# A change to a kernel

A Trainium2 kernel in raw Bass. Each change is traced through the code before it is run; then its result is given, and at the end why.

## The inputs

From the reference program:

~~~python
D_MODEL = 1024
BATCH = 1
SEQ = 512
DEPTH = 1
HEAD_DIM = 64
N_HEADS_MOBA = 8
N_HEADS_SWA = 8
N_KV_SWA = 2
N_HEADS = N_HEADS_MOBA + N_HEADS_SWA
MIX_WIDTH = N_HEADS * HEAD_DIM
W_MOBA = N_HEADS_MOBA * HEAD_DIM
W_SWA = N_HEADS_SWA * HEAD_DIM
W_SWA_KV = N_KV_SWA * HEAD_DIM
IN_COLS = 3 * W_MOBA + W_SWA + 2 * W_SWA_KV
IN_SPLITS = [W_MOBA, 2 * W_MOBA, 3 * W_MOBA, 3 * W_MOBA + W_SWA, 3 * W_MOBA + W_SWA + W_SWA_KV]
MOBA_BLOCK = 256
MOBA_TOPK = 3
MOBA_Q_CHUNK = 64
SWA_WINDOW = 128
SWA_BLOCK = 128
NUM_BUCKETS = 32
MAX_DISTANCE = 128
D_FF = 2816
RMS_EPS = 1e-6
FFN_RES_WEIGHT = 0.5
NEG = -1e30
kernel_name = "hymba_moba_swa_macaron_layer"
_drawn_inputs = setup_inputs
def setup_inputs(seed: int = 0) -> dict:
    key = jax.random.key(seed)
    ks = jax.random.split(key, 19)
    f32 = jnp.float32
    def gain(k, n):
        return 1.0 + 0.05 * jax.random.normal(k, (DEPTH, n), f32)
    def dense(k, fan_in, fan_out):
        return jax.random.normal(k, (DEPTH, fan_in, fan_out), f32) * fan_in ** -0.5
    return {
        "x": jax.random.normal(ks[0], (BATCH, SEQ, D_MODEL), f32),
        "ffn1_pre_g": gain(ks[1], D_MODEL),
        "ffn1_w_gate": dense(ks[2], D_MODEL, D_FF),
        "ffn1_w_up": dense(ks[3], D_MODEL, D_FF),
        "ffn1_w_down": dense(ks[4], D_FF, D_MODEL),
        "ffn1_post_g": gain(ks[5], D_MODEL),
        "mix_pre_g": gain(ks[6], D_MODEL),
        "w_in": dense(ks[7], D_MODEL, IN_COLS),
        "rel_bias": 0.5 * jax.random.normal(ks[8], (NUM_BUCKETS, N_HEADS), f32),
        "moba_out_g": gain(ks[9], W_MOBA),
        "swa_sinks": 0.5 * jax.random.normal(ks[10], (DEPTH, N_HEADS_SWA), f32),
        "swa_out_g": gain(ks[11], W_SWA),
        "w_out": dense(ks[12], MIX_WIDTH, D_MODEL),
        "mix_post_g": gain(ks[13], D_MODEL),
        "ffn2_pre_g": gain(ks[14], D_MODEL),
        "ffn2_w_gate": dense(ks[15], D_MODEL, D_FF),
        "ffn2_w_up": dense(ks[16], D_MODEL, D_FF),
        "ffn2_w_down": dense(ks[17], D_FF, D_MODEL),
        "ffn2_post_g": gain(ks[18], D_MODEL),
    }
def setup_inputs(seed=0):
    import zlib
    import numpy as np
    out = dict(_drawn_inputs(seed))
    spreads = {}
    factors = {'swa_sinks': 8.0, 'ffn2_post_g': 3.67}
    for name, (base, spread) in spreads.items():
        noise = np.random.default_rng([zlib.crc32(name.encode()), seed]).standard_normal(out[name].shape)
        drawn = base * np.exp(spread * noise) if base else spread * noise
        out[name] = __import__('jax').numpy.asarray(drawn.astype(out[name].dtype))
    for name, factor in factors.items():
        out[name] = (out[name] * factor).astype(out[name].dtype)
    return out
~~~

## The kernel

This version passes the check below. Parts that the changes do not touch are left out, as marked.

~~~python
import math
from contextlib import ExitStack
import numpy as np
import concourse.bass as bass
from concourse import mybir
ALU = mybir.AluOpType
ACT = mybir.ActivationFunctionType
F32 = mybir.dt.float32
F32R = mybir.dt.float32r
BF16 = mybir.dt.bfloat16
P = 128
D = 1024
T = 512
F = 2816
KD = D // P
NT = T // P
NF = F // P
HD = 64
W_MOBA = 512
W_SWA = 512
BUCKETS = 32
MAX_DISTANCE = 128
WINDOW = 128
EPS = 1e-6
NEG = -1e30
BIG = 3.0e38
SCALE = HD ** -0.5
RING = 4
UP1 = 0
DOWN1 = UP1 + 2 * NF
IN = DOWN1 + NF
OUT = IN + 18
UP2 = OUT + D // P
DOWN2 = UP2 + 2 * NF
PANELS = DOWN2 + NF
LEAD = 2
PAIRS = 4
UNITS = 16
DRAIN = 3
AT_SQUARE, AT_NORMALISE, AT_TURN, AT_SPLIT = (11, 12, 13, 14), (12, 14, 15, 16), (14, 16, 17, 18), (14, 17, 18, 19)
SPLIT_AT = (1, 5, 9, 13)
LAST_SPLIT_AT = (1, 3, 5, 15)
TAB = 640
def bucket_ranges():
    exact = BUCKETS // 2
    def bucket(n):
        if n < exact:
            return n
        large = exact + int(np.float32(np.log(np.float32(n) / np.float32(exact)) / np.float32(math.log(MAX_DISTANCE / exact)))
                            * np.float32(BUCKETS - exact))
        return min(large, BUCKETS - 1)
    of = [bucket(n) for n in range(T)]
    return [(of.index(b), T - of[::-1].index(b)) for b in range(BUCKETS)]
def build(nc, x, ffn1_pre_g, ffn1_w_gate, ffn1_w_up, ffn1_w_down, ffn1_post_g, mix_pre_g, w_in, rel_bias,
# ... lines 55 to 57 left out
    with ctx:
        def sb(name, shape, dt=F32, scope=ctx):
            return scope.enter_context(nc.sbuf_tensor(name, shape, dt))
        def sem(name):
            return ctx.enter_context(nc.semaphore(name))
        ps = ctx.enter_context(nc.psum_tensor("ps", [P, 8, 512], F32))
        xres = sb("xres", [P, NT, D])
        xT_hi = sb("xT_hi", [P, KD, T], F32R)
        xT_lo = sb("xT_lo", [P, KD, T], F32R)
# ... lines 67 to 73 left out
        xn = sb("xn", [P, 2, D])
        tmp = sb("tmp", [P, D])
        junk = sb("junk", [P, 2, D], BF16)
        ident = sb("ident", [P, P])
        expo = sb("expo", [P, 2])
        ssy = sb("ssy", [P, 12])
        msy = sb("msy", [P, 12])
        rsy = sb("rsy", [P, 12])
        ssx = sb("ssx", [P, 12])
        msx = sb("msx", [P, 12])
# ... lines 84 to 91 left out
        with ExitStack() as only_ffn:
            hT = sb("hT", [P, NF, T], F32, only_ffn)
            hs_hi = sb("hs_hi", [P, RING, T], F32R, only_ffn)
            hs_lo = sb("hs_lo", [P, RING, T], F32R, only_ffn)
# ... lines 96 to 111 left out
        PITCH = 24 * TAB
        scratch = nc.dram_tensor("bias_rows", (P * PITCH,), F32, kind="Internal").ap()
        skewed = scratch[P - 1:P - 1 + P * (PITCH - 1)].rearrange("(q r) -> q r", r=PITCH - 1)
        x_loaded = [sem(f"x_loaded{t}") for t in range(NT)]
        gain_a, gain_b, gain_c, gain_d = sem("gain_a"), sem("gain_b"), sem("gain_c"), sem("gain_d")
        small_loaded = sem("small_loaded")
        raw_loaded = [sem(f"raw_loaded{s}") for s in range(RING)]
        hi_ready, lo_ready, panel_used = sem("hi_ready"), sem("lo_ready"), sem("panel_used")
        silu_done, h_done = sem("silu_done"), sem("h_done")
        hs_hi_ready, hs_lo_ready = sem("hs_hi_ready"), sem("hs_lo_ready")
        y_done, ssy_done, rsy_done = sem("y_done"), sem("ssy_done"), sem("rsy_done")
        branch_done, x_ready = sem("branch_done"), sem("x_ready")
        ssx_done, rsx_done, xn_ready = sem("ssx_done"), sem("rsx_done"), sem("xn_ready")
        xT_in_psum, xT_hi_ready, xT_lo_ready = sem("xT_in_psum"), sem("xT_hi_ready"), sem("xT_lo_ready")
        const_ready, pool_step, ident_ready = sem("const_ready"), sem("pool_step"), sem("ident_ready")
        ms_done = sem("ms_done")
        rows_ready, rows_stored = sem("rows_ready"), sem("rows_stored")
        nsink_ready = sem("nsink_ready")
        ks_ready, vs_ready, vT_ready, turned_values = sem("ks_ready"), sem("vs_ready"), sem("vT_ready"), sem("turned_values")
        qs_ready, qm_ready, km_ready, vm_ready = sem("qs_ready"), sem("qm_ready"), sem("km_ready"), sem("vm_ready")
        bias_s_loaded, bias_m_loaded, sink_ready = sem("bias_s_loaded"), sem("bias_m_loaded"), sem("sink_ready")
        scores_done, logits_done, exp_done = sem("scores_done"), sem("logits_done"), sem("exp_done")
        pT_in_psum, pT_by_act, pT_by_dve = sem("pT_in_psum"), sem("pT_by_act"), sem("pT_by_dve")
        pv_done, rinv_done, att_done = sem("pv_done"), sem("rinv_done"), sem("att_done")
        ssa_done, rsa_done, an_ready = sem("ssa_done"), sem("rsa_done"), sem("an_ready")
        aT_in_psum, aT_hi_ready, aT_lo_ready = sem("aT_in_psum"), sem("aT_hi_ready"), sem("aT_lo_ready")
        out_stored = sem("out_stored")
        dve_held = sem("dve_held")
        def bank2(tok):
            return ps[:, 2 * tok:2 * tok + 2, :].rearrange("p b n -> p (b n)")
        def att_cols(h):
            return slice(W_MOBA, D) if h < NT else slice(0, W_MOBA)
        def att_bank(h):
            return 1 if h < NT else 6 + h % 2
        def unit(k):
            win, e, qt = k < 8, k // 4 % 2, k % 4
            return win, e, qt, list(range(max(qt - 1, 0), qt + 1)) if win else list(range(qt + 1))
        def lagging(i, k, lag):
            return (i, k - lag) if k >= lag else (i - 1, k - lag + UNITS)
        def has_lagging(k, lag, first):
            return k - lag < UNITS and (k >= lag or not first)
        def wait_loaded(eng, c, i=0):
            n = c // RING + i + 1
            if c % RING == 0 and c >= IN:
                n = n + (c // RING + i - IN // RING if c < UP2 else UP2 // RING - 1 - IN // RING)
            eng.wait_ge(raw_loaded[c % RING], 16 * n)
        def wait_split(eng, c, i=0):
            eng.wait_ge(hi_ready, c + 4 * i + 1)
            eng.wait_ge(lo_ready, c + 4 * i + 1)
        def stationary_weights(c):
            return [w[:, c % RING, :].rearrange("p (k f) -> p k f", f=P) for w in (w_hi, w_lo)]
        block = ctx.enter_context(nc.Block())
        def hold_here(eng, counter):
            eng.sem_inc(counter, 1)
        @block.sync
        def _(sp):
            def load_x(t):
                sp.dma_start(xres[:, t, :], x[0, t * P:(t + 1) * P, :]).then_inc(x_loaded[t], 16)
            def wait_free(c, i):
                sp.wait_ge(lo_ready, c + 4 * i - RING + 1)
            def column_panel(c, i, w, col, free=True):
                if free:
                    wait_free(c, i)
                sp.dma_start(raw[:, c % RING, :].rearrange("p (k f) -> p k f", f=P),
                             w[0, :, bass.ds(col, P)].rearrange("(k p) f -> p k f", p=P)) \
                    .then_inc(raw_loaded[c % RING], 16)
            def row_panel(c, i, w, row):
                wait_free(c, i)
                parts = 2 if c % RING == 0 and IN <= c < UP2 else 1
                for n in range(parts):
                    cols = slice(n * (D // parts), (n + 1) * (D // parts))
                    sp.dma_start(raw[:, c % RING, cols], w[0, bass.ds(row, P), cols]).then_inc(raw_loaded[c % RING], 16)
            def up_panels(base, w_gate, w_up):
                if base == 0:
                    for j in range(RING):
                        load_x(j)
                        if j % 2 == 0:
                            continue
                        for p in (j - 1, j):
                            column_panel(p, 0, (w_gate, w_up)[p % 2], p // 2 * P, free=False)
                with sp.Fori(1 if base == 0 else 0, NF // 2) as i:
                    for j in range(RING):
                        column_panel(base + j, i, (w_gate, w_up)[j % 2], (2 * i + j // 2) * P)
            def down_panels(base, w):
                for d in range(2):
                    row_panel(base + d, 0, w, d * P)
                with sp.Fori(0, (NF - 2) // RING) as i:
                    for j in range(RING):
                        row_panel(base + 2 + j, i, w, (2 + 4 * i + j) * P)
            up_panels(UP1, ffn1_w_gate, ffn1_w_up)
            down_panels(DOWN1, ffn1_w_down)
            window_q = 3 * W_MOBA
            window_kv = window_q + W_SWA
# ... lines 205 to 215 left out
            for d in range(D // P):
                row_panel(OUT + d, 0, w_out, (d + W_MOBA // P) * P % D)
            up_panels(UP2, ffn2_w_gate, ffn2_w_up)
            down_panels(DOWN2, ffn2_w_down)
            for t in range(NT):
                sp.wait_ge(x_ready, 9 + t)
                sp.dma_start(out[0, t * P:(t + 1) * P, :], xres[:, t, :]).then_inc(out_stored, 16)
            sp.wait_ge(out_stored, 16 * NT)
        @block.gpsimd
        def _(pool):
            def gain(dst, src, done, c0=0, n=D):
                pool.dma_start(dst[:, c0:c0 + n], src.to_broadcast([P, n])).then_inc(done, 16)
# ... lines 228 to 234 left out
            def inverse_rms(ss, ms, rs, done, scale):
                eps = EPS * (4 if scale == 4.0 / D else 1)
                nc.gpsimd.tensor_scalar(ms, ss, scale, eps, ALU.mult, ALU.add).then_inc(ms_done, 1)
                n_ms[0] += 1
                pool.wait_ge(ms_done, n_ms[0])
                nc.gpsimd.tensor_tensor(rs, ms, expo[:, 0:ms.shape[1]], ALU.pow).then_inc(done, 1)
            def pre(n):
                pool.wait_ge(ssx_done, n + 1)
                inverse_rms(ssx[:, n:n + 1], msx[:, n:n + 1], rsx[:, n:n + 1], rsx_done, 1.0 / D)
            def of_att(h):
                pool.wait_ge(ssa_done, h + 1)
                inverse_rms(ssa[:, h:h + 1], msa[:, h:h + 1], rsa[:, h:h + 1], rsa_done, 1.0 / W_MOBA)
            def post(m, scale):
                pool.wait_ge(ssy_done, m + 1)
                inverse_rms(ssy[:, m:m + 1], msy[:, m:m + 1], rsy[:, m:m + 1], rsy_done, scale)
            for t in range(NT):
                pre(t)
# ... lines 252 to 259 left out
            pool.wait_ge(small_loaded, 48)
            nc.gpsimd.tensor_scalar(nsink[:, :], sinks[:, :], -1.0, None, ALU.mult).then_inc(nsink_ready, 1)
            for b, (first, end) in enumerate(bucket_ranges()):
                nc.gpsimd.tensor_copy(rows[:, :, T - end:T - first],
# ... lines 264 to 274 left out
            for t in range(NT):
                post(t, 4.0 / D)
                pre(4 + t)
            pool.wait_ge(branch_done, 4)
            gain(g_b, mix_post_g, gain_b)
            pool.wait_ge(xn_ready, 8)
# ... lines 281 to 283 left out
            def step_operands(i, first):
                if not first:
                    pool.wait_ge(logits_done, 16 * i - 8)
                    pool.wait_ge(exp_done, 16 * i - 8)
# ... lines 288 to 291 left out
                for parity in range(2):
                    nc.gpsimd.tensor_copy(s_win[:, :, parity, 2 * P:2 * P + 1],
                                          nsink[:, :].rearrange("p (e h) -> p e h", e=2)[:, :, bass.ds(i, 1)]) \
                        .then_inc(sink_ready, 1)
                if not first:
                    pool.wait_ge(logits_done, 16 * i)
                pool.dma_start(bias_m[:, :, :], two_rows(i * (2 * TAB), TAB, T)).then_inc(bias_m_loaded, 16)
            def two_rows(offset, pitch, n):
                return skewed[:, bass.ds(offset, 2 * pitch)].rearrange("q (e r) -> q e r", e=2)[:, :, 0:n]
# ... lines 301 to 311 left out
        def _(pe):
            def three_passes(dst, a, b, start, stop):
                nc.tensor.matmul(dst, a[0], b[0], start=start, stop=False)
                nc.tensor.matmul(dst, a[0], b[1], start=False, stop=False)
                return nc.tensor.matmul(dst, a[1], b[0], start=False, stop=stop)
            def columns_product(c, bank, ks=range(KD), tokens=slice(0, T)):
                w = stationary_weights(c)
                for k in ks:
                    last = three_passes(ps[:, bank, tokens], [v[:, k, :] for v in w],
                                        [xT_hi[:, k, tokens], xT_lo[:, k, tokens]], k == 0, k == KD - 1)
                return last
            def first_panels(c, banks, n):
                for half in range(2):
                    pe.wait_ge(xT_hi_ready, 2 * (n + 2 * half + 2))
                    pe.wait_ge(xT_lo_ready, 2 * (n + 2 * half + 2))
                    for j in range(RING):
                        if half == 0:
                            wait_split(pe, c + j)
                        last = columns_product(c + j, banks[j], tokens=slice(T // 2 * half, T // 2 * (half + 1)))
                        if half == 1:
                            last.then_inc(panel_used, 1)
                        elif j in (0, 2):
                            transposes(n + 2 + j // 2)
            def up_tile(base, i, t):
                before = 0 if base == UP1 else NF
                pe.wait_ge(h_done, before + 2 * i + t - 1)
                for side in range(2):
                    wait_split(pe, base + 2 * t + side, i)
                    columns_product(base + 2 * t + side, 2 * side + t).then_inc(panel_used, 1)
            def up(base, n):
                first_panels(base, (0, 2, 1, 3), n)
                with pe.Fori(1, NF // 2) as i:
                    for t in range(2):
                        up_tile(base, i, t)
            def row_products(c, act_hi, act_lo, tok, start, stop, halves=(0, 1)):
                lhs = [act_hi[:, tok * P:(tok + 1) * P], act_lo[:, tok * P:(tok + 1) * P]]
                for half in halves:
                    cols = slice(512 * half, 512 * half + 512)
                    last = three_passes(ps[:, 2 * tok + half, :], lhs,
                                        [w_hi[:, c % RING, cols], w_lo[:, c % RING, cols]], start, stop)
                return last
            def down_panel(base, d, i=0, start=False):
                c = base + d
                wait_split(pe, c, i)
                n = (0 if base == DOWN1 else NF) + d + 4 * i + 1
                pe.wait_ge(hs_hi_ready, n)
                pe.wait_ge(hs_lo_ready, n)
                for tok in (2, 3, 0, 1):
                    if start and tok == 0:
                        pe.wait_ge(h_done, NF if base == DOWN1 else 2 * NF)
                    last = row_products(c, hs_hi[:, d % RING, :], hs_lo[:, d % RING, :], tok, start, False)
                last.then_inc(panel_used, 1)
            def transposes(n):
                tok = n % NT
                pe.wait_ge(xn_ready, n + 1)
                for k in range(KD):
                    last = nc.tensor.transpose(ps[:, 2 * tok + k // 4, k % 4 * P:(k % 4 + 1) * P],
                                               xn[:, n % 2, k * P:(k + 1) * P], ident[:, :])
                last.then_inc(xT_in_psum, 1)
            def last_rows(c0, acts, chain, staged=None):
                for tok in range(NT):
                    for j in range(RING):
                        if tok == 0:
                            wait_split(pe, c0 + j)
                            if staged is not None:
                                pe.wait_ge(hs_hi_ready, staged + j + 1)
                                pe.wait_ge(hs_lo_ready, staged + j + 1)
                        a_hi, a_lo = acts(j)
                        last = row_products(c0 + j, a_hi, a_lo, tok, False, j == RING - 1)
                        if tok == NT - 1:
                            last.then_inc(panel_used, 1)
                        elif j == RING - 1:
                            last.then_inc(y_done, 1)
                        if chain is not None and tok >= 2 and j == 1:
                            transposes(chain + tok - 2)
            def down(base, chain):
                for d in range(2):
                    down_panel(base, d, start=d == 0)
                with pe.Fori(0, (NF - 2) // RING - 1) as i:
                    for j in range(RING):
                        down_panel(base, 2 + j, i)
                d0 = NF - RING
                last_rows(base + d0, lambda j: (hs_hi[:, (d0 + j) % RING, :], hs_lo[:, (d0 + j) % RING, :]), chain,
                          (0 if base == DOWN1 else NF) + d0)
            pe.wait_ge(ident_ready, 1)
            for t in range(2):
                transposes(t)
            up(UP1, 0)
            down(DOWN1, 4)
            def values_to_tokens():
                for tok in range(NT):
                    last = nc.tensor.transpose(ps[:, 1, tok * P:(tok + 1) * P], vT[:, tok * P:(tok + 1) * P], ident[:, :])
                last.then_inc(turned_values, 1)
            def project(i, k, following):
                j = k // 4
                if k == 9:
                    pe.wait_ge(vT_ready, i + 2)
                    values_to_tokens()
# ... lines 410 to 423 left out
                if k % 4 == 3:
                    last.then_inc(panel_used, 1)
            def scores(i, k):
                win, e, qt, kts = unit(k)
                g = UNITS * i + k
                if k == 0:
                    pe.wait_ge(qs_ready, i + 1)
                if k == 1 and isinstance(i, int) and i == 0:
                    pe.wait_ge(qm_ready, 1)
                if k == 8:
                    pe.wait_ge(km_ready, i + 1)
                if k >= 2:
                    pe.wait_ge(logits_done, g - 1)
                elif not isinstance(i, int):
                    pe.wait_ge(logits_done, g - 1)
                elif g >= 2:
# ... lines 440 to 444 left out
            def turn(i, k, first):
                win, e, qt, kts = unit(k)
                g = UNITS * i + k
                pe.wait_ge(exp_done, g + 1)
                if k >= 2 or not first:
                    pe.wait_ge(pT_by_act if k % 2 == 0 else pT_by_dve, 8 * i + k // 2)
                for n in range(len(kts)):
                    last = nc.tensor.transpose(ps[:, 4 + k % 2, n * P:(n + 1) * P], prob[:, k % RING, n * P:(n + 1) * P],
                                               ident[:, :])
                last.then_inc(pT_in_psum, 1)
            def values(i, k, first):
                win, e, qt, kts = unit(k)
                pe.wait_ge(pT_by_act if k % 2 == 0 else pT_by_dve, 8 * i + k // 2 + 1)
                if qt == 0 and (k >= 8 or not first):
                    pe.wait_ge(att_done, 4 * i + k // 4 - 1)
                if k == 8:
                    pe.wait_ge(vm_ready, i + 1)
                v = vs if win else vm
                for n, kt in enumerate(kts):
                    last = nc.tensor.matmul(ps[:, 6 + k // 4 % 2, qt * HD:(qt + 1) * HD], pT[:, k % 2, n * P:(n + 1) * P],
                                            v[:, kt, HD * e:HD * e + HD], start=n == 0, stop=n == len(kts) - 1)
                last.then_inc(pv_done, 1)
# ... lines 467 to 485 left out
            def window_rows(d, tok, halves=(0, 1)):
                k = W_MOBA // P + d
                return row_products(OUT + d, xT_hi[:, k, :], xT_lo[:, k, :], tok, d == 0, False, halves)
            def window_output(k):
                if k in AT_TURN:
                    att_transposes(AT_TURN.index(k))
                if 15 <= k < 15 + RING:
                    d = k - 15
                    if k == 15:
                        pe.wait_ge(km_ready, PAIRS)
                        pe.wait_ge(aT_hi_ready, 1)
                        pe.wait_ge(aT_lo_ready, 1)
                    wait_split(pe, OUT + d)
                    window_rows(d, 0, (0,))
            def attention(i, first, following):
                for k in range(UNITS if following else UNITS + DRAIN):
                    if k < UNITS:
                        scores(i, k)
                    if has_lagging(k, 2, first):
                        turn(*lagging(i, k, 2), first)
                    if has_lagging(k, 3, first):
                        values(*lagging(i, k, 3), first)
                    if k < UNITS:
                        project(i, k, following)
                    if not following:
                        window_output(k)
            attention(0, True, True)
# ... lines 513 to 518 left out
            for d in range(RING):
                for tok in (1, 2):
                    if d == 0 and tok == 1:
                        pe.wait_ge(logits_done, PAIRS * UNITS)
                    elif d == 0:
# ... lines 524 to 527 left out
                    att_transposes(NT + d - 1)
            att_transposes(2 * NT - 1)
            for d in range(RING):
                if d == 0:
                    pe.wait_ge(aT_lo_ready, 2 * NT)
                window_rows(d, 3).then_inc(panel_used, 1)
            last_rows(OUT + RING, lambda j: (xT_hi[:, j, :], xT_lo[:, j, :]), 8)
            up(UP2, 8)
            down(DOWN2, None)
        @block.scalar
        def _(act):
            def split_hi(c, i=0, first=False):
                wait_loaded(act, c, i)
                if not first:
                    act.wait_ge(panel_used, c + 4 * i - RING + 1)
                nc.scalar.activation(w_hi[:, c % RING, :], raw[:, c % RING, :], ACT.Copy).then_inc(hi_ready, 1)
            squares = []
            def square_sum(src, dst, done, count):
                if len(squares) >= 2:
                    act.wait_ge(*squares[-2])
                nc.scalar.activation(junk[:, len(squares) % 2, 0:src.shape[1]], src, ACT.Square, accum_out=dst) \
                    .then_inc(done, 1)
                squares.append((done, count))
            def sum_y(m):
                if m % NT < NT - 1:
                    act.wait_ge(y_done, (NT - 1) * (m // NT) + m % NT + 1)
                else:
                    act.wait_ge(panel_used, (DOWN1 + NF, OUT + D // P, DOWN2 + NF)[m // NT])
                square_sum(bank2(m % NT), ssy[:, m:m + 1], ssy_done, m + 1)
            def sum_x(n, y=None):
                if y is not None:
                    act.wait_ge(x_ready, y + 1)
                square_sum(xres[:, n % NT, :], ssx[:, n:n + 1], ssx_done, n + 1)
            def turned_hi(n):
                tok = n % NT
                act.wait_ge(xT_in_psum, n + 1)
                for b in range(2):
                    nc.scalar.activation(xT_hi[:, 4 * b:4 * b + 4, tok * P:(tok + 1) * P],
                                         ps[:, 2 * tok + b, :].rearrange("p (k t) -> p k t", t=P), ACT.Copy) \
                        .then_inc(xT_hi_ready, 1)
            def silu(base, i, t):
                n = (0 if base == UP1 else NF) + 2 * i + t
                act.wait_ge(panel_used, base + 4 * i + 2 * t + 1)
                if not isinstance(i, int) or base == UP2:
                    act.wait_ge(h_done, n - 1)
                nc.scalar.activation(tmp[:, 512 * t:512 * t + 512], ps[:, t, :], ACT.Silu).then_inc(silu_done, 1)
            def up(base, down_base):
                for t in range(2):
                    split_hi(base + RING + t)
                    silu(base, 0, t)
                for d in range(2):
                    stage_hidden(down_base, d)
                with act.Fori(1, NF // 2) as i:
                    for t in range(2):
                        for side in range(2):
                            split_hi(base + 2 * t + side + LEAD, i)
                        silu(base, i, t)
            def stage_hidden(base, d, i=0):
                if d >= RING or not isinstance(i, int):
                    act.wait_ge(panel_used, base + d + 4 * i - RING + 1)
                act.wait_ge(h_done, (0 if base == DOWN1 else NF) + d + 4 * i + 1)
                nc.scalar.activation(hs_hi[:, d % RING, :], hT[:, bass.ds(d + 4 * i, 1), :].rearrange("p a t -> p (a t)"),
                                     ACT.Copy).then_inc(hs_hi_ready, 1)
            def down(base, chain):
                for d in range(2):
                    split_hi(base + d + LEAD)
                    stage_hidden(base, d + LEAD)
                with act.Fori(0, (NF - 2) // RING - 1) as i:
                    for j in range(RING):
                        split_hi(base + 2 + j + LEAD, i)
                        stage_hidden(base, 2 + j + LEAD, i)
                for d in range(NF - RING, NF - LEAD):
                    split_hi(base + d + LEAD)
                    stage_hidden(base, d + LEAD)
            def norms(m, n, following):
                for t in range(2):
                    sum_y(m + t)
                    sum_x(n + t, m + t)
                turned_hi(n)
                sum_y(m + 2)
                split_hi(following)
                turned_hi(n + 1)
                split_hi(following + 1)
                sum_x(n + 2, m + 2)
                sum_y(m + 3)
                split_hi(following + 2)
                turned_hi(n + 2)
                sum_x(n + 3, m + 3)
                split_hi(following + 3)
                turned_hi(n + 3)
            for t in range(0, NT, 2):
                for u in (t, t + 1):
                    act.wait_ge(x_loaded[u], 16)
                    sum_x(u)
                if t == 2:
                    split_hi(2, first=True)
                    split_hi(3, first=True)
                    turned_hi(2)
                    turned_hi(3)
                else:
                    split_hi(0, first=True)
                    turned_hi(0)
                    turned_hi(1)
                    split_hi(1, first=True)
            up(UP1, DOWN1)
            down(DOWN1, 4)
            norms(0, 4, IN)
            def evacuate(dst, wait, count, ready, bank, scale=1.0):
                act.wait_ge(wait, count)
                nc.scalar.activation(dst, ps[:, bank, :], ACT.Copy, scale=scale).then_inc(ready, 1)
            def project(i, k, following):
                at = SPLIT_AT if following else LAST_SPLIT_AT
                if k in at:
                    split_hi(IN + 4 + LEAD + at.index(k), i)
                if k == 4:
                    evacuate(km[:, :], panel_used, IN + 4 * i + 5, km_ready, 0)
                if k == 10:
                    evacuate(vm[:, :, :].rearrange("p t c -> p (t c)"), turned_values, i + 2, vm_ready, 1)
                if k == 12 and following:
                    evacuate(qs[:, :], panel_used, IN + 4 * i + 7, qs_ready, 0, SCALE)
            def exponent(i, k, first):
                win, e, qt, kts = unit(k)
                g = UNITS * i + k
                act.wait_ge(logits_done, g + 1)
                if k >= RING or not first:
                    act.wait_ge(pT_in_psum, g - RING + 1)
                if k % 4 == 0 and not first:
                    act.wait_ge(att_done, 4 * i + k // 4 - 3)
                if k == 0:
                    act.wait_ge(sink_ready, 3 * (i + 1))
                n = len(kts) * P
                src = s_win[:, e, k % 2, 2 * P - n:2 * P + 1] if win else s_moba[:, k % 2, 0:n]
                nc.scalar.activation(prob[:, k % RING, 0:n + win], src, ACT.Exp, scale=-1.0, bias=nmax[:, k:k + 1],
                                     accum_out=psumrow[:, k:k + 1]).then_inc(exp_done, 1)
            def evacuate_turned(i, k, first):
                if k % 2:
                    return
                n = len(unit(k)[3]) * P
                act.wait_ge(pT_in_psum, UNITS * i + k + 1)
                if k >= 2 or not first:
                    act.wait_ge(pv_done, UNITS * i + k - 1)
                nc.scalar.activation(pT[:, 0, 0:n], ps[:, 4, 0:n], ACT.Copy).then_inc(pT_by_act, 1)
            evacuate(ksT[:, :], panel_used, IN + 1, ks_ready, 0)
            split_hi(IN + 4)
            split_hi(IN + 5)
            evacuate(vs[:, :, :].rearrange("p t c -> p (t c)"), turned_values, 1, vs_ready, 1)
            evacuate(qs[:, :], panel_used, IN + 3, qs_ready, 2, SCALE)
            def sum_att(h):
                square_sum(att[:, h % NT, att_cols(h)], ssa[:, h:h + 1], ssa_done, h + 1)
            def att_hi(h):
                tok, k0 = h % NT, att_cols(h).start // P
                act.wait_ge(aT_in_psum, h + 1)
                nc.scalar.activation(xT_hi[:, k0:k0 + 4, tok * P:(tok + 1) * P],
                                     ps[:, att_bank(h), :].rearrange("p (k t) -> p k t", t=P), ACT.Copy) \
                    .then_inc(aT_hi_ready, 1)
            def window_output(k):
                if k in AT_SQUARE:
                    if k == AT_SQUARE[0]:
                        act.wait_ge(att_done, 4 * PAIRS - 2)
                    sum_att(AT_SQUARE.index(k))
                if k in AT_SPLIT:
                    att_hi(AT_SPLIT.index(k))
            def attention(i, first, following):
                for k in range(UNITS if following else UNITS + DRAIN):
                    if k < UNITS:
                        exponent(i, k, first)
                    if has_lagging(k, 2, first):
                        evacuate_turned(*lagging(i, k, 2), first)
                    if k < UNITS:
                        project(i, k, following)
                    if not following:
                        window_output(k)
            attention(0, True, True)
            with act.Fori(1, PAIRS - 1) as i:
                attention(i, False, True)
            attention(PAIRS - 1, False, False)
            att_hi(NT - 1)
            act.wait_ge(att_done, 4 * PAIRS)
            for t in range(NT):
                sum_att(NT + t)
            for t in range(NT):
                att_hi(NT + t)
            for d in range(RING):
                split_hi(OUT + RING + d)
            norms(4, 8, UP2)
            up(UP2, DOWN2)
            down(DOWN2, None)
            for t in range(NT):
                sum_y(8 + t)
        @block.vector
        def _(dve):
            def split_lo(c, i=0):
                dve.wait_ge(hi_ready, c + 4 * i + 1)
                nc.vector.tensor_tensor(w_lo[:, c % RING, :], raw[:, c % RING, :], w_hi[:, c % RING, :].bitcast(F32),
                                        ALU.subtract).then_inc(lo_ready, 1)
            def branch(m, g):
                dve.wait_ge(rsy_done, m + 1)
                if m % NT:
                    dve.wait_ge(x_ready, m)
                nc.vector.scalar_tensor_tensor(out=tmp[:, :], in0=bank2(m % NT), scalar=rsy[:, m:m + 1], in1=g[:, :],
                                               op0=ALU.mult, op1=ALU.mult).then_inc(branch_done, 1)
            def residual(m):
                dve.wait_ge(branch_done, m + 1)
                nc.vector.tensor_tensor(xres[:, m % NT, :], xres[:, m % NT, :], tmp[:, :], ALU.add).then_inc(x_ready, 1)
            def normalise(n, g):
                dve.wait_ge(rsx_done, n + 1)
                if n >= 2:
                    dve.wait_ge(xT_in_psum, n - 1)
                nc.vector.scalar_tensor_tensor(out=xn[:, n % 2, :], in0=xres[:, n % NT, :], scalar=rsx[:, n:n + 1],
                                               in1=g[:, :], op0=ALU.mult, op1=ALU.mult).then_inc(xn_ready, 1)
            def turned_lo(n):
                tok = n % NT
                for b in range(2):
                    dve.wait_ge(xT_hi_ready, 2 * n + b + 1)
                    span = (slice(None), slice(4 * b, 4 * b + 4), slice(tok * P, (tok + 1) * P))
                    nc.vector.tensor_tensor(xT_lo[span], ps[:, 2 * tok + b, :].rearrange("p (k t) -> p k t", t=P),
                                            xT_hi[span].bitcast(F32), ALU.subtract).then_inc(xT_lo_ready, 1)
            def hidden(base, i, t):
                n = (0 if base == UP1 else NF) + 2 * i + t
                dve.wait_ge(silu_done, n + 1)
                dve.wait_ge(panel_used, base + 4 * i + 2 * t + 2)
                nc.vector.tensor_tensor(hT[:, bass.ds(2 * i + t, 1), :].rearrange("p a t -> p (a t)"),
                                        ps[:, 2 + t, :], tmp[:, 512 * t:512 * t + 512], ALU.mult).then_inc(h_done, 1)
            def up(base, down_base):
                for t in range(2):
                    split_lo(base + RING + t)
                    hidden(base, 0, t)
                for d in range(2):
                    stage_hidden(down_base, d)
                with dve.Fori(1, NF // 2) as i:
                    for t in range(2):
                        for side in range(2):
                            split_lo(base + 2 * t + side + LEAD, i)
                        hidden(base, i, t)
            def stage_hidden(base, d, i=0):
                dve.wait_ge(hs_hi_ready, (0 if base == DOWN1 else NF) + d + 4 * i + 1)
                nc.vector.tensor_tensor(hs_lo[:, d % RING, :], hT[:, bass.ds(d + 4 * i, 1), :].rearrange("p a t -> p (a t)"),
                                        hs_hi[:, d % RING, :].bitcast(F32), ALU.subtract).then_inc(hs_lo_ready, 1)
            def down(base):
                for d in range(2):
                    split_lo(base + d + LEAD)
                    stage_hidden(base, d + LEAD)
                with dve.Fori(0, (NF - 2) // RING - 1) as i:
                    for j in range(RING):
                        split_lo(base + 2 + j + LEAD, i)
                        stage_hidden(base, 2 + j + LEAD, i)
                for d in range(NF - RING, NF - LEAD):
                    split_lo(base + d + LEAD)
                    stage_hidden(base, d + LEAD)
            def norms(m, n, g_post, g_pre, following):
                for t in range(2):
                    branch(m + t, g_post)
                    residual(m + t)
                    normalise(n + t, g_pre)
                turned_lo(n)
                branch(m + 2, g_post)
                split_lo(following)
                residual(m + 2)
                turned_lo(n + 1)
                split_lo(following + 1)
                normalise(n + 2, g_pre)
                branch(m + 3, g_post)
                residual(m + 3)
                split_lo(following + 2)
                turned_lo(n + 2)
                normalise(n + 3, g_pre)
                split_lo(following + 3)
                turned_lo(n + 3)
            dve.wait_ge(gain_a, 16)
            for t in range(0, NT, 2):
                normalise(t, g_a)
                normalise(t + 1, g_a)
                if t == 2:
                    split_lo(2)
                    split_lo(3)
                    turned_lo(2)
                    turned_lo(3)
                else:
                    split_lo(0)
                    turned_lo(0)
                    turned_lo(1)
                    split_lo(1)
            up(UP1, DOWN1)
            down(DOWN1)
            dve.wait_ge(gain_b, 16)
            dve.wait_ge(gain_c, 16)
            norms(0, 4, g_b, g_c, IN)
            def evacuate(dst, count, ready, bank, scale=1.0):
                dve.wait_ge(panel_used, count)
                nc.vector.tensor_scalar(dst, ps[:, bank, :], scale, None, ALU.mult).then_inc(ready, 1)
            def project(i, k, following):
                at = SPLIT_AT if following else LAST_SPLIT_AT
                if k in at:
                    split_lo(IN + 4 + LEAD + at.index(k), i)
                if k == 8:
                    evacuate(vT[:, :], IN + 4 * i + 6, vT_ready, 1)
            def queries(i):
                evacuate(qm[:, :], IN + 4 * i + 4, qm_ready, 1, SCALE)
            def logits(i, k, first):
                win, e, qt, kts = unit(k)
                g = UNITS * i + k
                dve.wait_ge(scores_done, g + 1)
                if k >= 2 or not first:
                    dve.wait_ge(exp_done, g - 1)
                n = len(kts) * P
# ... lines 833 to 835 left out
                if k == 8:
                    dve.wait_ge(bias_m_loaded, 16 * (i + 1))
                if not isinstance(i, int):
                    hold_here(dve, dve_held)
                nc.vector.tensor_tensor_reduce(
                    out=s_win[:, e, k % 2, 2 * P - n:2 * P] if win else s_moba[:, k % 2, 0:n],
                    in0=ps[:, 2 + k % 2, 0:n], in1=bias_s[:, e, 2 * P - n:2 * P] if win else bias_m[:, e, T - n:T],
                    scale=-1.0, scalar=nsink_now[:, e:e + 1] if win else BIG, op0=ALU.add, op1=ALU.min,
                    accum_out=nmax[:, k:k + 1]).then_inc(logits_done, 1)
            def evacuate_turned(i, k, first):
                if k % 2 == 0:
                    return
                n = len(unit(k)[3]) * P
                dve.wait_ge(pT_in_psum, UNITS * i + k + 1)
                if k >= 2 or not first:
                    dve.wait_ge(pv_done, UNITS * i + k - 1)
                nc.vector.tensor_copy(pT[:, 1, 0:n], ps[:, 5, 0:n]).then_inc(pT_by_dve, 1)
            def head_done(i, h):
                g = 4 * i + h
                win, e = h < 2, h % 2
                dve.wait_ge(pv_done, 4 * (g + 1))
                dve.wait_ge(exp_done, 4 * (g + 1))
                nc.vector.reciprocal(rinv[:, 4 * h:4 * h + 4], psumrow[:, 4 * h:4 * h + 4]).then_inc(rinv_done, 1)
                dve.wait_ge(rinv_done, g + 1)
                col = W_MOBA + (i + 4 * e) * HD if win else (2 * i + e) * HD
                nc.vector.tensor_tensor(att[:, :, bass.ds(col, HD)],
                                        ps[:, 6 + e, 0:4 * HD].rearrange("p (t c) -> p t c", c=HD),
                                        rinv[:, 4 * h:4 * h + 4].rearrange("p (t a) -> p t a", a=1)
                                        .to_broadcast([P, NT, HD]), ALU.mult).then_inc(att_done, 1)
            evacuate(vT[:, :], IN + 2, vT_ready, 1)
            evacuate(qm[:, :], IN + 4, qm_ready, 3, SCALE)
            split_lo(IN + 4)
            split_lo(IN + 5)
            def normalise_att(h):
                dve.wait_ge(rsa_done, h + 1)
                if h >= NT:
                    dve.wait_ge(aT_in_psum, h - NT + 1)
                cols = att_cols(h)
                nc.vector.scalar_tensor_tensor(out=xn[:, h % 4 // 2, h % 2 * 512:(h % 2 + 1) * 512],
                                               in0=att[:, h % NT, cols], scalar=rsa[:, h:h + 1], in1=g_a[:, cols],
                                               op0=ALU.mult, op1=ALU.mult).then_inc(an_ready, 1)
            def att_lo(h):
                tok, k0 = h % NT, att_cols(h).start // P
                dve.wait_ge(aT_hi_ready, h + 1)
                span = (slice(None), slice(k0, k0 + 4), slice(tok * P, (tok + 1) * P))
                nc.vector.tensor_tensor(xT_lo[span], ps[:, att_bank(h), :].rearrange("p (k t) -> p k t", t=P),
                                        xT_hi[span].bitcast(F32), ALU.subtract).then_inc(aT_lo_ready, 1)
            def window_output(k):
                if k in AT_NORMALISE:
                    if k == AT_NORMALISE[0]:
                        dve.wait_ge(gain_a, 48)
                    normalise_att(AT_NORMALISE.index(k))
                if k in AT_SPLIT:
                    att_lo(AT_SPLIT.index(k))
            def attention(i, first, following):
                for k in range(UNITS if following else UNITS + DRAIN):
# ... lines 892 to 895 left out
                    if k in (7, 10, 15):
                        head_done(i, (k - 6) // 4)
                    if k == 3 and not first:
                        head_done(i - 1, 3)
                    if k == 1 and not first:
                        queries(i)
                    if k < UNITS:
                        project(i, k, following)
                    if not following:
                        window_output(k)
                if not following:
                    head_done(i, 3)
            attention(0, True, True)
# ... lines 909 to 917 left out
            for d in range(RING):
                split_lo(OUT + RING + d)
            dve.wait_ge(gain_b, 32)
            dve.wait_ge(gain_c, 32)
# ... lines 922 to 928 left out
_INS = ['x', 'ffn1_pre_g', 'ffn1_w_gate', 'ffn1_w_up', 'ffn1_w_down', 'ffn1_post_g', 'mix_pre_g', 'w_in', 'rel_bias',
        'moba_out_g', 'swa_sinks', 'swa_out_g', 'w_out', 'mix_post_g', 'ffn2_pre_g', 'ffn2_w_gate', 'ffn2_w_up',
        'ffn2_w_down', 'ffn2_post_g']
_OUTS = [((1, T, D), 'float32')]
def kernel(**inputs):
# ... lines 934 to 939 left out
    for name in _INS:
        a = _np.ascontiguousarray(inputs[name])
        arrays[f"in_{name}_dram"] = a
        args.append(nc.dram_tensor(f"in_{name}_dram", a.shape, _mybir.dt.from_np(a.dtype), kind="ExternalInput").ap())
    for i, (shape, dtype) in enumerate(_OUTS):
        dt = _mybir.dt.from_np(_np.dtype(dtype))
        args.append(nc.dram_tensor(f"out_{i}_dram", shape, dt, kind="ExternalOutput").ap())
# ... lines 947 to 951 left out
~~~

## The check

Each version is built for the chip and then run in the instruction-level simulator with its race detector on. The run must end, and the outputs must be finite and agree with the reference within bounds. A version can fail by a data race, a semaphore race, a deadlock, NaN or inf, wrong values, a read of memory that it has not written, or a refusal by the build. The simulator fills memory that was never written with NaN and refuses most reads of bytes that still belong to an earlier tile.

## Change 1, to the kernel above

~~~diff
--- before.py
+++ after.py
@@ -382,7 +382,7 @@
                             last.then_inc(panel_used, 1)
                         elif j == RING - 1:
                             last.then_inc(y_done, 1)
-                        if chain is not None and tok >= 2 and j == 1:
+                        if chain is not None and tok >= 2 and j == 0:
                             transposes(chain + tok - 2)
             def down(base, chain):
                 for d in range(2):
@@ -600,15 +600,16 @@
                     split_hi(base + d + LEAD)
                     stage_hidden(base, d + LEAD)
             def norms(m, n, following):
-                for t in range(2):
-                    sum_y(m + t)
-                    sum_x(n + t, m + t)
+                sum_y(m)
+                sum_x(n, m)
+                sum_y(m + 1)
                 turned_hi(n)
+                sum_x(n + 1, m + 1)
                 sum_y(m + 2)
                 split_hi(following)
                 turned_hi(n + 1)
+                sum_x(n + 2, m + 2)
                 split_hi(following + 1)
-                sum_x(n + 2, m + 2)
                 sum_y(m + 3)
                 split_hi(following + 2)
                 turned_hi(n + 2)
@@ -721,14 +722,15 @@
                 nc.vector.tensor_tensor(w_lo[:, c % RING, :], raw[:, c % RING, :], w_hi[:, c % RING, :].bitcast(F32),
                                         ALU.subtract).then_inc(lo_ready, 1)
             def branch(m, g):
-                dve.wait_ge(rsy_done, m + 1)
+                dve.wait_ge(ssy_done, m + 1)
                 if m % NT:
                     dve.wait_ge(x_ready, m)
-                nc.vector.scalar_tensor_tensor(out=tmp[:, :], in0=bank2(m % NT), scalar=rsy[:, m:m + 1], in1=g[:, :],
-                                               op0=ALU.mult, op1=ALU.mult).then_inc(branch_done, 1)
+                nc.vector.tensor_tensor(tmp[:, :], bank2(m % NT), g[:, :], ALU.mult).then_inc(branch_done, 1)
             def residual(m):
                 dve.wait_ge(branch_done, m + 1)
-                nc.vector.tensor_tensor(xres[:, m % NT, :], xres[:, m % NT, :], tmp[:, :], ALU.add).then_inc(x_ready, 1)
+                dve.wait_ge(rsy_done, m + 1)
+                nc.vector.scalar_tensor_tensor(out=xres[:, m % NT, :], in0=tmp[:, :], scalar=rsy[:, m:m + 1],
+                                               in1=xres[:, m % NT, :], op0=ALU.mult, op1=ALU.add).then_inc(x_ready, 1)
             def normalise(n, g):
                 dve.wait_ge(rsx_done, n + 1)
                 if n >= 2:
@@ -775,14 +777,16 @@
                     split_lo(base + d + LEAD)
                     stage_hidden(base, d + LEAD)
             def norms(m, n, g_post, g_pre, following):
-                for t in range(2):
-                    branch(m + t, g_post)
-                    residual(m + t)
-                    normalise(n + t, g_pre)
+                branch(m, g_post)
+                residual(m)
+                normalise(n, g_pre)
+                branch(m + 1, g_post)
+                residual(m + 1)
                 turned_lo(n)
+                normalise(n + 1, g_pre)
                 branch(m + 2, g_post)
+                residual(m + 2)
                 split_lo(following)
-                residual(m + 2)
                 turned_lo(n + 1)
                 split_lo(following + 1)
                 normalise(n + 2, g_pre)
~~~

### Trace

1. The diff, in order.
   - PE `last_rows`: `transposes(chain + tok - 2)` moves from after `j == 1` to after `j == 0`. It touches banks 0-3, `xn_ready` and `xT_in_psum`.
   - ACT `norms`: `turned_hi(n)` moves ahead of `sum_x(n + 1, m + 1)`, and `sum_x(n + 2, m + 2)` moves ahead of `split_hi(following + 1)`.
   - DVE `branch`: waits on `ssy_done` instead of `rsy_done` and computes y·g into `tmp`, with no scalar.
   - DVE `residual`: gains `dve.wait_ge(rsy_done, m + 1)` and computes tmp·rsy + xres in place.
   - DVE `norms`: `turned_lo(n)` moves ahead of `normalise(n + 1)`, and `residual(m + 2)` moves ahead of `split_lo(following)`.

2. PE hunk: which banks are open? At tok 2, j 0, row products go to banks 4 and 5, and `transposes(4)` (chain 4) writes banks 0 and 1. At tok 3, products go to banks 6 and 7 and `transposes(5)` writes banks 2 and 3. A transpose's flag clears has_written bits only in its own bank, so the open sums in 4-7 keep theirs. Banks 0 and 1 were closed by tok 0, whose last matmul carried `y_done`. The move disturbs no accumulation.

3. Can `transposes(4)` overwrite y before it is read? It waits `xn_ready` >= 5, which is `normalise(4)`. That waits `rsx_done` 5, from `pre(4)` on `ssx_done` 5, from `sum_x(4, 0)` on `x_ready` 1, from `residual(0)` on `branch_done` 1. `branch(0)` is the last reader of banks 0 and 1, and it waited `ssy_done` 1, so ACT's `sum_y(0)` is also finished. For `transposes(5)`, `xn_ready` >= 6 leads the same way to `x_ready` 2, `branch_done` 2 and `ssy_done` 2. Banks 2 and 3 are free.

4. Does dropping the `rsy_done` wait in `branch` let two engines into one bank? The other reader of `bank2(m % NT)` is `sum_y(m)`, and `ssy_done` is incremented by that very activation, on completion. Sums on `ssy_done` come only from `square_sum` in ACT order, with counts 1 to 12 matching m + 1. `branch` reads neither `ssy` nor `rsy` now. The value m + 1 identifies `sum_y(m)`, and no collision follows.

5. What else hung on the removed wait? `tmp` reuse: for m % 4 != 0, `x_ready` >= m remains, so `residual(m - 1)` has read `tmp`. For m = 4, `ssy_done` 5 comes from an activation issued after `sum_x(7, 3)`, which waited `x_ready` 4; so `residual(3)` is done. For m = 8, `sum_y(8)` likewise follows `sum_x(11, 7)`, which waited `x_ready` 8. Against `hidden` reading `tmp`: `h_done` is awaited by `stage_hidden` on ACT well before any y exists. All the `tmp` reuses stay ordered.

6. `residual`: operands. `in0=tmp` is ordered by `branch_done` m + 1; `rsy[:, m:m + 1]` is written by the pool's `pow`, which increments `rsy_done`, now awaited. `in1` and `out` are the same bytes of `xres`, element for element, in fp32 SBUF. The Trainium skill warns of a same-engine read after write without a semaphore; `branch_done` and the later `rsx_done` supply those waits. All SBUF inputs begin at partition 0, so the quadrant hazard does not arise. The new `tensor_tensor` has one PSUM input (`bank2`) and one SBUF input, which respects the limit of one PSUM tensor input. The arithmetic is (y·g)·r + x against (y·r)·g + x: the same up to rounding, with `tmp` of ordinary size.

7. Who writes or reads `xres` meanwhile? `sum_x(n, y)` waits `x_ready` y + 1; `normalise` follows through `rsx_done`; the output DMA waits `x_ready` 9 + t. `g_b` is still read only in `branch`, and the pool's reload waits `branch_done` 4. The post gain cannot be replaced early.

8. Does the new order deadlock? Chain m = 0, n = 4, f = IN.
   - ACT: `sum_y0, sum_x4, sum_y1, turned_hi4, sum_x5, sum_y2, split f, turned_hi5, sum_x6, split f+1, sum_y3, split f+2, turned_hi6, sum_x7, split f+3, turned_hi7`.
   - DVE: `branch0, res0, norm4, branch1, res1, turned_lo4, norm5, branch2, res2, split f, turned_lo5, split f+1, norm6, branch3, res3, ...`.
   - Pool: post 0, pre 4, post 1, pre 5, post 2, pre 6, ... The ACT sums still alternate y, x, y, x.

   `turned_hi(4)` needs PE's T4 at tok 2 j 0, which needs `norm4`; everything for it precedes on ACT and DVE. `sum_y1` needs only tok 1. `sum_x5` needs `res1`, which stands before `turned_lo4`; `res1` needs post 1, fed by `sum_y1`. `norm5` needs `sum_x5`. `sum_y2` needs `y_done` 3, after T4 on PE. T5 needs `norm5`, already reachable.

9. Continuing: `split_hi(IN)` waits `panel_used` IN - 3, incremented by tok 3 j 0, issued before T5. `sum_x6` needs `res2`, before `split_lo(f)` on DVE; `res2` needs post 2, behind pre 5 (fed by `sum_x5`) and `sum_y2`. `turned_hi5` needs T5. `split f+1` needs IN - 2, from tok 3 j 1, just after T5. `sum_y3` needs `panel_used` IN, all of tok 3. `norm6` needs `sum_x6` and `xT_in_psum` 5. The rest keeps its former order, and every wait points backwards.

10. `first_panels` after chain 8: half 0 waits both xT counts 2·(8 + 2) = 20, meaning turned 8 and 9 are complete before banks 0-3 are overwritten. T10 follows j 0 and needs `norm10`, which lies behind `split_lo(f + 1)`; `split_hi(f + 1)` needs only tok 3 j 1. T11 after j 2 needs `norm11`, reached via `turned_lo10` from T10. Panel 2's `wait_split` needs `split f+2`, which precedes `turned_hi10`. No cycle closes.

11. Chain 8: the stationary operand is `xT_hi[:, j, tok]`, and `turned_hi(8)` overwrites tok 0 columns. T8 is issued after all tok 0 products, and matmuls complete in program order per the Trainium skill, so `xT_in_psum` 9 covers those reads. `turned_hi(9)` overwrites tok 1 after T9 in tok 3. `turned_lo` waits `xT_hi_ready`, hence the same point.

12. `xn` slots: `normalise(n)` still waits `xT_in_psum` n - 1; `normalise(9)` writes slot 1, last used by `transposes(7)` and the earlier attention transposes, all before `y_done` on PE. `junk` parity and `squares[-2]` are formed in trace order, so the reordered sums carry their own matching waits.

13. Left out, at least partly: `att_transposes`, the pool's second post and pre loop, and the DVE tail calling `branch` and `residual`. The printed functions show every call of `residual` carries its own `rsy_done` wait. `sum_y(8 + t)` increments `ssy_done`, so the tail needs nothing new.

14. Weighing: no fault was found in races, cycles, operands or values. The riskiest new access is `branch` reading `bank2` before rsy exists, closed by `dve.wait_ge(ssy_done, m + 1)`; the earlier transposes are closed by `pe.wait_ge(xn_ready, n + 1)`. The forecast is a pass, with the unseen lines as the remaining doubt.

Verdict before the run: it passes the check (chance of passing: 92 in 100).

### Result

The version passed the check.

## Why change 1 passed

A near version failed with a data race:

~~~text
PsumBankConflict: PSUM bank conflict (core 0): Activation READ(ps) and the earlier DVE READ(ps) both use PSUM bank 0, partitions 0-31, and nothing orders them: the earlier instruction is DVE instruction #123 and engine Activation is only synchronized with DVE instructions through #122.
Prior Instruction I-4353 : DVE TensorTensor wait:S[y_done]>=1 out=[dt.float32@tmp_set:[[1024, 128], [1, 1024]]] in=[dt.float32@ps_set:[[4096, 128], [1, 1024]], dt.float32@g_b_set:[[1024, 128], [1, 1024]]] op=AluOpType.mult  update:S[branch_done]++1
[cut]
~~~

From that version to this one:

~~~diff
--- before.py
+++ after.py
@@ -138,9 +138,4 @@
         out_stored = sem("out_stored")
         dve_held = sem("dve_held")
-        def wait_y(eng, m):
-            if m % NT < NT - 1:
-                eng.wait_ge(y_done, (NT - 1) * (m // NT) + m % NT + 1)
-            else:
-                eng.wait_ge(panel_used, (DOWN1 + NF, OUT + D // P, DOWN2 + NF)[m // NT])
         def bank2(tok):
             return ps[:, 2 * tok:2 * tok + 2, :].rearrange("p b n -> p (b n)")
@@ -555,5 +550,8 @@
                 squares.append((done, count))
             def sum_y(m):
-                wait_y(act, m)
+                if m % NT < NT - 1:
+                    act.wait_ge(y_done, (NT - 1) * (m // NT) + m % NT + 1)
+                else:
+                    act.wait_ge(panel_used, (DOWN1 + NF, OUT + D // P, DOWN2 + NF)[m // NT])
                 square_sum(bank2(m % NT), ssy[:, m:m + 1], ssy_done, m + 1)
             def sum_x(n, y=None):
@@ -725,5 +723,5 @@
                                         ALU.subtract).then_inc(lo_ready, 1)
             def branch(m, g):
-                wait_y(dve, m)
+                dve.wait_ge(ssy_done, m + 1)
                 if m % NT:
                     dve.wait_ge(x_ready, m)
~~~

The riskiest place is `branch(m)`, which no longer waits for `rsy_done`. It reads `bank2(m % NT)` on the vector engine, and `sum_y(m)` on the scalar engine reads the same two PSUM banks. The skill page on PSUM counts reads against reads: two engines in one bank and quadrant at once collide. So the two reads need an order, although neither writes the bank.

The passing version supplies it with `dve.wait_ge(ssy_done, m + 1)`. `square_sum` puts that increment on the very activation that reads the bank, so the vector read starts after it completes. Before the change, `rsy_done` gave the same order through the Pool engine.

The near version called `wait_y(dve, m)` there, so both engines waited only for the matmuls. Its message shows this: `DVE TensorTensor wait:S[y_done]>=1` reads `ps` and `g_b` and increments `branch_done`, which is `branch(0)`; it conflicts with an Activation read in bank 0, partitions 0-31, and nothing orders them. The Activation instruction is not shown; by the bank and the wait it is likely `sum_y(0)`.

On a chip. No chip run of this version is shown, and a pass in the simulator leaves that open.

The trace in hindsight. The forecast was right. Step 4 decided it: it named the other reader of `bank2(m % NT)` and the increment that orders the two reads; step 3 covered the earlier transposes by the same chain. Step 10 is right in "Panel 2's `wait_split` needs `split f+2`, which precedes `turned_hi10`": in ACT `norms`, `turned_hi(n + 2)` with n = 8 follows `split_hi(following + 2)`. The step's "T11 after j 2 needs `norm11`, reached via `turned_lo10` from T10" holds too; Step 13 rested on left-out lines, the vector tail and the Pool's second loop; the pass settles both for the simulator.

To carry over. When a change moves a PSUM read ahead of a wait it used to sit behind, list every other engine that reads the same bank and find the wait that still orders the pair, since two reads collide as well.
